# A change to a kernel

A Trainium2 kernel in raw Bass. Each change is traced through the code before it is run; then its result is given, and at the end why.

## The inputs

From the reference program:

~~~python
D_MODEL = 1024
BATCH = 1
SEQ = 256
DEPTH = 2
CHUNK = 64
Q_BLOCK = 128
EPS = 1e-6
A_HEADS = 4
A_QK_DIM = 32
A_V_DIM = 64
B_HEADS = 6
B_DIM = 64
CONV_WIDTH = 4
C_HEADS = 6
C_Q_LORA = 192
C_KV_LORA = 128
C_NOPE = 64
C_ROPE = 32
C_V_DIM = 64
ROPE_THETA = 10000.0
D_MIX = A_HEADS * A_V_DIM + B_HEADS * B_DIM + C_HEADS * C_V_DIM
IN_SIZES = (A_HEADS * A_QK_DIM, A_HEADS * A_QK_DIM, A_HEADS * A_QK_DIM, A_HEADS * A_QK_DIM, A_HEADS * A_V_DIM,
            B_HEADS * B_DIM, B_HEADS * B_DIM, B_HEADS * B_DIM, B_HEADS * B_DIM, B_HEADS, B_HEADS,
            C_Q_LORA, C_KV_LORA, C_ROPE)
IN_WIDTH = sum(IN_SIZES)
D_FF = 3584
N_EXPERTS = 8
TOP_K = 2
EXPERT_BLOCK = 256
kernel_name = "hybrid_hymba_diff_mlstm_mla_moe_block"
~~~

## The kernel

This version passes the check below. Parts that the changes do not touch are left out, as marked.

~~~python
from contextlib import ExitStack
import numpy as np
import concourse.bass as bass
from concourse import mybir
F32 = mybir.dt.float32
F32R = mybir.dt.float32r
I32 = mybir.dt.int32
U32 = mybir.dt.uint32
ALU = mybir.AluOpType
ACT = mybir.ActivationFunctionType
AX = mybir.AxisListType
P = 128
T, D, L = 256, 1024, 2
TB = T // P
KD = D // P
CHUNK, EPS = 64, 1e-6
AH, AQ, AV = 4, 32, 64
BH, BD, CW = 6, 64, 4
CH, CQL, CKV, CN, CR, CV = 6, 192, 128, 64, 32, 64
FF, NE = 3584, 8
# ... lines 21 to 27 left out
SLOTS, SW = 7, 256
FT = FF // P
STAGES = FT // 2
EARLY = SLOTS - D // SW
USES = 3 * STAGES
# ... lines 33 to 35 left out
HI = 3
WIDE = 192
SLOTS_E = 2 * SLOTS
C_ID, C_TRI, C_CAUS, C_MU, C_MK, C_IOTA, C_ROT, C_FREQ, C_SEL, C_END = 0, 128, 256, 384, 512, 640, 1152, 1184, 1185, 1193
PAIRS = 2 * T
# ... lines 41 to 62 left out
def weight_uses():
# ... lines 64 to 79 left out
    for s in range(STAGES):
# ... lines 81 to 83 left out
        uses.append(("down", 0, s))
# ... lines 85 to 88 left out
def expert_uses():
    uses = []
    for s in range(STAGES):
        uses += [("gu", s, 0), ("gu", s, 1)]
        if s:
            uses.append(("down", s - 1))
    return uses + [("down", STAGES - 1)]
def pack_weights(inputs):
# ... lines 97 to 101 left out
    for kind, a, b in weight_uses():
# ... lines 103 to 108 left out
        elif kind == "down":
# ... lines 110 to 113 left out
def pack_experts(inputs):
    uses = expert_uses()
    out = np.empty((NE, len(uses), P, KD * SW), np.float32)
    tall = {k: inputs[f"w_{k}_e"][0].reshape(NE, KD, P, STAGES, SW) for k in ("gate", "up")}
    flat = inputs["w_down_e"][0].reshape(NE, STAGES, 2, P, D)
    for i, (kind, s, *half) in enumerate(uses):
        if kind == "down":
            out[:, i].reshape(NE, P, 2, D)[...] = flat[:, s].transpose(0, 2, 1, 3)
        else:
            for g, name in enumerate(("gate", "up")):
                k = slice(half[0] * KD // 2, (half[0] + 1) * KD // 2)
# ... lines 125 to 183 left out
def build(nc, ap, out, ypairs):
# ... lines 185 to 188 left out
    expert_at = {u: i for i, u in enumerate(expert_list)}
    assert len(expert_list) == USES and USES % SLOTS_E == 0
# ... lines 191 to 196 left out
    with ExitStack() as ctx:
        def sb(name, shape, dt=F32):
            return ctx.enter_context(nc.sbuf_tensor(name, shape, dt))
        def ps(name, shape):
            return ctx.enter_context(nc.psum_tensor(name, shape, F32))
        def sem(name):
            return ctx.enter_context(nc.semaphore(name))
# ... lines 204 to 211 left out
        with nc.sbuf_tensor("ring_parts", [P, SLOTS, KD * SW], F32R) as ring_parts:
# ... lines 213 to 216 left out
        with nc.sbuf_tensor("scr_parts", [P, KD * T], F32R) as scr_parts:
            pass
        scr = sb("scr", [P, KD, T])
        with nc.sbuf_tensor("h_parts", [P, 2, KD, T], F32R) as h_parts:
            pass
        tok = sb("tok", [P, TB, D])
        mixT = sb("mixT", [P, KD, T])
        con = sb("con", [P, C_END])
# ... lines 225 to 238 stand in the diff
        lam_in = sb("lam_in", [AQ, 4, L])
        lam_pr = sb("lam_pr", [AQ, 2, L])
        lam_e = sb("lam_e", [P, 2, L])
        lam_v = sb("lam_v", [P, L, 2])
# ... lines 243 to 263 left out
        with nc.sbuf_tensor("parts", [P, ARENA], F32R) as parts:
# ... lines 265 to 319 left out
        h_hi, h_lo = h_parts[:, 0, :, :], h_parts[:, 1, :, :]
# ... lines 321 to 324 left out
        sel = cut_parts("ffn", TB, PAIRS)
        cut("ffn", KD * SW - TB * PAIRS)
        w_hi_e = [scr_parts[:, :], parts[:, 0:KD * SW], cut_parts("ffn", KD * SW)]
        assert len(w_hi_e) == HI
        x_hi, x_lo = ([h_parts[:, i, :, j * P:(j + 1) * P] for j in range(TB)] for i in range(2))
# ... lines 330 to 334 left out
        xs = cut("ffn", KD * PAIRS + PAIRS)
# ... lines 336 to 345 left out
        zero8 = cut("route", NE)
        slot = cut("route", 2 * TB)
        msq = cut("route", TB)
        rstd = cut("route", TB)
# ... lines 350 to 356 stand in the diff
        y2 = tok
        ring_at = top["ffn"]
        ring_e = [ring[:, (n_before + i) % SLOTS, :, :] for i in range(SLOTS)] + [cut("ffn", KD, SW) for _ in range(SLOTS_E - SLOTS)]
        w_lo_e = [ring_parts[:, (n_before + i) % SLOTS, :] for i in range(SLOTS)]
        w_lo_e += [parts[:, ring_at + i * KD * SW:ring_at + (i + 1) * KD * SW] for i in range(SLOTS_E - SLOTS)]
# ... lines 362 to 366 left out
        iota = con[:, C_IOTA:C_IOTA + PAIRS]
# ... lines 368 to 382 left out
        params = [(prow[a:b, i, :], src) for i, rows_ in enumerate((rows1, rows2)) for a, b, src in rows_]
# ... lines 384 to 398 left out
        landed_e = [sem(f"landed_e{i}") for i in range(SLOTS_E)]
# ... lines 400 to 444 left out
        gu_full = sem("gu_full")
        silu_done = sem("silu_done")
        act_ready = sem("act_ready")
# ... lines 448 to 452 left out
        hlo_ready = sem("hlo_ready")
        table_ready = sem("table_ready")
        sel_ready = sem("sel_ready")
        xg_full = sem("xg_full")
# ... lines 457 to 462 stand in the diff
        end_full = sem("end_full")
        y1_scaled = sem("y1_scaled")
        y_summed = sem("y_summed")
        ysq_ready = sem("ysq_ready")
        msq_ready = sem("msq_ready")
        end_rstd = sem("end_rstd")
        conv_hi = sem("conv_hi")
        conv_lo = sem("conv_lo")
        x_split = sem("x_split")
        hi_used = sem("hi_used")
# ... lines 473 to 481 left out
        KINDS = ("gate", "up", "down")
        def dense_use(kind, s):
            return 3 * s + KINDS.index(kind)
        def split_free(d):
            s, kind = divmod(d - SPLITS, 3)
            return (down_done if kind == 2 else gu_full), 2 * s + 2
        def split_after(t):
            s = t // 2 + 1
            if s == STAGES:
                return []
            return [dense_use("down", s)] if t % 2 else [dense_use("gate", s), dense_use("up", s)]
# ... lines 493 to 496 left out
        def experts(eng, name, emit, first_variant=128):
# ... lines 498 to 504 left out
            with nc.body(label("next"), valid_engines=own):
                eng.reg_add(turn, turn, 1)
                eng.br_lt(turn, NE, on_true=label("pick"), on_false=label("done"))
# ... lines 508 to 524 left out
            nc.switch_bb(label("done"))
        def blocks(n):
            return [(j, min(P, n - j * P)) for j in range((n + P - 1) // P)]
        def gate_up_of(m, u):
            w = SW if m > 32 else P
            if m == P:
                return PG[:, u % 2, 0:w], PG[:, u % 2, w:2 * w], slice(0, P), w
            return PG[0:P // 2, u % 2, 0:w], PG[P // 2:P, u % 2, 0:w], slice(P // 2, P), w
# ... lines 533 to 537 left out
        def units(n):
            bl = blocks(n)
            return [(s * len(bl) + j, s, j, m) for s in range(STAGES) for j, m in bl]
# ... lines 541 to 546 left out
        def at_unit(e, n, u):
            return e * FT + (FT + (u + 1) * (2 // len(blocks(n))))
        def at_own(e, n, u):
            return e * FT + (u + 1) * (2 // len(blocks(n)))
        def turns(n):
            bl = [(j, m) for j, m in blocks(n)]
            return [(i, j, m) for i, (j, m) in enumerate(sorted(bl, key=lambda x: x[1]))]
# ... lines 554 to 563 left out
        def _(sp):
# ... lines 565 to 573 left out
            for u, (kind, a, b) in enumerate(uses):
                if u >= SLOTS:
                    sp.wait_ge(*last_reader(*uses[u - SLOTS]))
# ... lines 577 to 582 left out
                src = ap["weights"][0:1, at:at + P * n].rearrange("o (p c) -> p (o c)", p=P)
                if n < KD * SW:
                    src = src.rearrange("p (k c) -> p k c", k=KD)
                at += P * n
                sp.dma_start(slot, src).then_inc(landed[slot_of[u]], 16)
            def expert_use(i, e):
                slot = ring_e[i % SLOTS_E].rearrange("p k c -> p (k c)")
                src = ap["experts"][bass.ds(e * (USES * P) + i * P, P), :]
                sp.dma_start(slot, src).then_inc(landed_e[i % SLOTS_E], 16)
            def last_use(i, e):
                kind, s = expert_list[(i - SLOTS_E) % USES][0:2]
                return down_done if kind == "down" else gu_full, e * FT + ((FT if i >= SLOTS_E else 0) + 2 * s + 2)
            for i in range(EARLY):
                sp.wait_ge(*last_reader(*uses[n_before - SLOTS + i]))
                expert_use(i, 0)
            sp.wait_ge(y_full, 3)
# ... lines 599 to 611 stand in the diff
            sp.wait_ge(out_done, 16 * TB)
        @block.tensor
        def _(pe):
            mm = nc.tensor.matmul
# ... lines 616 to 633 left out
            def stats(kind, n, q):
# ... lines 635 to 645 left out
                for b in range(TB):
                    last = mm(bank[:, b:b + 1], s4[:, b * P:(b + 1) * P], ones[:, 0:1], start=True, stop=True)
# ... lines 648 to 651 left out
                for b in range(TB):
                    last = mm(bank[:, b * P:(b + 1) * P], ones[:, :], diag[:, b, :], start=True, stop=True)
# ... lines 654 to 679 left out
            def split_product(out_, w, x, c, first, last):
                c = slice(c, c + P)
# ... lines 682 to 696 left out
            def down_tile(t):
                d = dense_use("down", t // 2)
                pe.wait_ge(split_lo, d + 1)
                for k in range(KD):
                    last = split_product(Yk[:, k, :], d % SPLITS, (act_hi[:, t % 2, :], act_lo[:, t % 2, :]),
                                         t % 2 * D + k * P, t == 0 and k % 2 == 0, t == FT - 1)
                return last
            def mixer(l):
# ... lines 705 to 726 left out
                def a_unit(h, b):
# ... lines 728 to 730 left out
                    r = slice(AQ * h, AQ * (h + 1))
# ... lines 732 to 838 left out
                for i in range(4):
                    bank = take_sc((("rot", i), l))
                    src = qall[CN:CN + CR, 2 * i:2 * i + 2, :].rearrange("p h t -> p (h t)") if i < 3 else zT[CN:CN + CR, :]
                    n = 2 * T if i < 3 else T
                    mm(bank[CN:CN + CR, 0:n], rot, src, start=True, stop=True).then_inc(sc_full, 1)
# ... lines 844 to 888 left out
                for h in range(BH):
# ... lines 890 to 897 left out
                    r = slice(BD * (h % 2), BD * (h % 2) + BD)
# ... lines 899 to 944 left out
                for c in range(D // SW):
                    s = slot("out", c)
                    for j in range(2):
                        for k in range(KD):
                            last = mm(Yk[:, 2 * c + j, :], ring[:, s, k, j * P:(j + 1) * P], mixT[:, k, :],
# ... lines 950 to 974 left out
            for t in range(FT + 1):
                if t < FT:
                    if t >= 2:
                        pe.wait_ge(act_ready, t - 1)
                    gu_tile(t).then_inc(gu_full, 1)
                if t == 3:
                    ada_columns(ADA_DENSE)
                if t >= 1:
                    pe.wait_ge(act_ready, t)
# ... lines 984 to 1005 left out
            for b in range(TB):
                last = mm(bank[:, b * NE:(b + 1) * NE], s4[:, b * P:(b + 1) * P], strip_sum, start=True, stop=True)
# ... lines 1008 to 1020 left out
            for k in range(KD):
                f = slice(k * P, (k + 1) * P)
# ... lines 1023 to 1028 left out
            pe.sem_inc(ye_ready, 2)
            def landed_unit(e, *unit):
                i = expert_at[unit]
                pe.wait_ge(landed_e[i % SLOTS_E], e * (16 * USES // SLOTS_E) + 16 * (i // SLOTS_E + 1))
                return ring_e[i % SLOTS_E].rearrange("p k c -> p (k c)")
            def turn(e, n, u, m):
                pe.wait_ge(act_ready, at_unit(e, n, u))
                if u >= 2:
                    pe.wait_ge(at_ready, at_own(e, n, u - 2))
                r, width = gate_up_of(m, u)[2:]
                for f in range(width // P):
                    last = mm(tr[u % 2][:, f * P:(f + 1) * P], actK[r, u % 2, f * P:(f + 1) * P], ident[r, :],
# ... lines 1041 to 1046 stand in the diff
                        pe.wait_ge(act_ready, at_unit(e, n, s - 2))
                    bank = PG[:, s % 2, :]
                    width = gate_up_of(n, s)[3]
                    for k in range(KD):
                        for i in range(P // n):
                            last = mm(bank[i * n:(i + 1) * n, 0:width], xe[:, k, 0:n],
                                      w[k // 4][:, k % 4, i * width:(i + 1) * width], start=(k == 0), stop=(k == KD - 1))
                    last.then_inc(gu_full, 2)
                def down(s):
                    w = landed_unit(e, "down", s).rearrange("p (f c) -> p f c", f=2)
                    pe.wait_ge(at_ready, at_own(e, n, s))
                    if s == 0:
                        pe.wait_ge(ye_ready, e * 2 + 2)
                    for f in range(2):
                        for o, c, width in outputs(0, n):
                            last = mm(o, actT[:, s % 2, f, 0:n], w[:, f, c:c + width],
                                      start=(s == 0 and f == 0), stop=(s == STAGES - 1 and f == 1))
                    last.then_inc(down_done, 2)
                for i in range(STAGES + 2):
                    if i < STAGES:
                        gate_up(i)
                    if 1 <= i <= STAGES:
# ... lines 1069 to 1085 stand in the diff
                        for k in range(KD // 2):
# ... lines 1087 to 1092 stand in the diff
                            last = mm(bank[:, 0:n], lo[:, k, i // 2, i % 2, :], h_parts[:, 0, h * KD // 2 + k, 0:n],
                                      start=False, stop=(h == 1 and k == KD // 2 - 1), skip_group_check=True)
                    if h == 1:
                        last.then_inc(gu_full, 2)
                def down_rest(s):
                    w = landed_unit(e, "down", s).rearrange("p (f c) -> p f c", f=2)
                    pe.wait_ge(act_ready, e * FT + FT + 2 * s + 2)
                    if s == 0:
                        pe.wait_ge(ye_ready, e * 2 + 2)
                    for f in range(2):
                        for o, c, width in outputs(1, n - P):
                            last = mm(o, wide_act[:, f, P:n], w[:, f, c:c + width],
                                      start=(s == 0 and f == 0), stop=(s == STAGES - 1 and f == 1))
                    last.then_inc(down_done, 1)
                def down_part(s, a, w, opens=False, closes=False):
                    w = w.rearrange("p (f c) -> p f c", f=2)
                    for f in range(2):
                        for o, c, width in outputs(0, P):
                            last = mm(o, a[:, s % 2, f, :], w[:, f, c:c + width],
                                      start=(opens and s == 0 and f == 0), stop=(closes and s == STAGES - 1 and f == 1))
                    return last
                def down(s):
                    q = expert_at["down", s]
                    hi_ready(e, q)
                    pe.wait_ge(at_ready, e * FT + 2 * s + 2)
                    down_part(s, at_hi, w_hi_e[q % HI], opens=True)
# ... lines 1119 to 1136 stand in the diff
                step = 2 // len(bl)
                def gate_up_part(s, h, x, w, opens=False, closes=False):
                    w = w.rearrange("p (k c) -> p k c", k=KD // 2)
                    for i, j, m in bl:
                        bank = PG[:, (s * len(bl) + i) % 2, :]
                        for k in range(KD // 2):
                            last = mm(bank, x[j][:, h * KD // 2 + k, :], w[:, k, :],
                                      start=(opens and k == 0), stop=(closes and k == KD // 2 - 1))
# ... lines 1145 to 1166 stand in the diff
                        u = s * len(bl) + i
                        for f in range(2):
                            for o, c, width in outputs(j, m):
                                last = mm(o, a[:, u % 2, f, :], w[:, f, c:c + width],
                                          start=(opens and s == 0 and f == 0), stop=(closes and s == STAGES - 1 and f == 1))
                        if closes:
                            last.then_inc(down_done, step)
                    return last
                def down(s):
                    q = expert_at["down", s]
                    if s == 0:
                        pe.wait_ge(ye_ready, e * 2 + 2)
                    hi_ready(e, q)
                    pe.wait_ge(at_ready, at_own(e, n, s * len(bl) + len(bl) - 1))
                    down_part(s, at_hi, w_hi_e[q % HI], opens=True)
                    down_part(s, at_lo, w_hi_e[q % HI]).then_inc(hi_used, 1)
                    lo_ready(e, q)
                    down_part(s, at_hi, w_lo_e[q % SLOTS_E], closes=True)
                for s in range(STAGES + 1):
                    if s < STAGES:
                        gate_up(s)
                    if s:
                        down(s - 1)
                    if s < STAGES:
                        for i, j, m in bl:
                            turn(e, n, s * len(bl) + i, m)
            def expert(e, n):
                pe.wait_ge(xe_ready, e + 1)
# ... lines 1195 to 1207 left out
        def _(act_e):
# ... lines 1209 to 1236 left out
            def mixer(l):
# ... lines 1238 to 1339 left out
                run(mixT[:, 0:2, :], bank.rearrange("p (a t) -> p a t", a=2), ACT.Copy, scale=gd[:, l:l + 1]).then_inc(free, 1)
                bank, free = tr_item("mt3")
                run(mixT[:, 6:8, :], bank.rearrange("p (a t) -> p a t", a=2), ACT.Copy).then_inc(free, 1)
            ae.dma_start(con[:, :], ap["consts"]).then_inc(x_in, 16)
            ae.dma_start(tok[:, :, :], ap["x"][0].rearrange("(b p) d -> p b d", p=P)).then_inc(x_in, 16)
            with nc.allow_non_contiguous_dma(reason="a few hundred single parameters, once"):
                for dst, src in params:
                    ae.dma_start(dst, src).then_inc(param_in, 16)
# ... lines 1348 to 1376 left out
            for i in range(2):
                k = slice(i * KD // 2, (i + 1) * KD // 2)
# ... lines 1379 to 1382 left out
            for t in range(FT):
                ae.wait_ge(gu_full, t + 1)
                if t >= 2:
                    ae.wait_ge(act_ready, t - 1)
# ... lines 1387 to 1391 left out
            squares_post(1, down_done, FT)
# ... lines 1393 to 1406 left out
            for k in range(0, KD, 2):
                ae.wait_ge(xg_full, k + 1)
                run(xs[:, k * PAIRS:(k + 1) * PAIRS], xg_banks[k], ACT.Copy).then_inc(xs_ready, 1)
            for b in range(TB):
                ae.sem_inc(y_stored[b], 16)
            ae.wait_ge(table_ready, 1)
            ae.wait_ge(xs_ready, KD)
            def silu(e, n, u, m):
                gate, up, r, width = gate_up_of(m, u)
                ae.wait_ge(gu_full, at_unit(e, n, u))
# ... lines 1417 to 1425 stand in the diff
            def turned_hi(e, n, u, m):
                ae.wait_ge(tp_full, at_own(e, n, u))
                if u >= 2:
                    ae.wait_ge(down_done, at_unit(e, n, u - 2))
                run(at_hi[:, u % 2, :, 0:m], turned_of(m, u), ACT.Copy).then_inc(athi_ready, 2 // len(blocks(n)))
# ... lines 1431 to 1437 stand in the diff
                def evict(s):
                    ae.wait_ge(gu_full, e * FT + FT + 2 * s + 2)
                    for i, pair in enumerate((PG, TRB)):
                        last = run(wide_lo[:, 2 * i:2 * i + 2, 0:n], pair[:, :, n:2 * n], ACT.Copy)
                    last.then_inc(low_copied, 1)
                    ae.wait_ge(act_ready, e * FT + FT + 2 * s + 1)
# ... lines 1444 to 1451 stand in the diff
                    elif s < STAGES - 1:
                        weights_hi(e, expert_at["gu", s + 1, 0])
                    evict(s)
                    if 0 < s < STAGES - 1:
                        weights_hi(e, expert_at["gu", s + 1, 1])
                    weights_hi(e, expert_at["down", s])
# ... lines 1458 to 1465 stand in the diff
                    while done < min(3 * s + 5, USES):
                        weights_hi(e, done)
                        done += 1
                    for i, j, m in bl:
                        turned_hi(e, n, s * len(bl) + i, m)
                    if done < USES:
                        weights_hi(e, done)
                        done += 1
# ... lines 1474 to 1479 stand in the diff
                for j, m in blocks(n):
                    for piece, c, width in outputs(j, m):
                        if c < D // 2:
                            last = run(yeK[0:m, j, c:c + width], piece, ACT.Copy)
                last.then_inc(ye_ready, 1)
                ae.wait_ge(ye_ready, e * 2 + 4)
                start = ae.value_load(first[0:1, bass.ds(e, 1)], min_val=0, max_val=PAIRS)
                for j, m in blocks(n):
# ... lines 1488 to 1493 stand in the diff
                run(y1[:, b, :], y1[:, b, :], ACT.Copy, scale=gt2[:, b, 0:1]).then_inc(y1_scaled, 1)
            for b in range(TB):
                ae.wait_ge(y_summed, b + 1)
                run(mixT[:, 4 * b:4 * b + 4, :].rearrange("p k t -> p (k t)"), y2[:, b, :], ACT.Square,
                    accum_out=msq[:, b:b + 1]).then_inc(ysq_ready, 1)
        @block.vector
        def _(ve):
# ... lines 1501 to 1515 left out
            def mean(kind, n):
                bank, free = tr_item(kind, n, "partial")
                V.tensor_copy(s4[:, :], bank[:, 0:T]).then_inc(free, 1)
# ... lines 1519 to 1521 left out
                for b in range(TB):
                    last = V.tensor_scalar(diag[:, b, :], ident, root_[:, b:b + 1], None, ALU.mult)
# ... lines 1524 to 1545 left out
            def ada(third):
# ... lines 1547 to 1551 left out
                m = slice(g * KD, (g + 1) * KD)
# ... lines 1553 to 1561 left out
            def mixer(l):
# ... lines 1563 to 1632 left out
                G = slice(0, BH)
                zero = scr[G, 7, :]
                mark(V.scalar_tensor_tensor(g_f[G, :], g_f[G, :], 0.0, g_e[G, :], ALU.min, ALU.subtract))
# ... lines 1636 to 1644 left out
                V.tensor_scalar(g_m[G, :], g_m[G, :], -1.0, None, ALU.mult).then_inc(gates_ready, 1)
# ... lines 1646 to 1748 left out
                V.tensor_copy(mixT[:, 5, :], bank[:, T:2 * T]).then_inc(free, 1)
# ... lines 1750 to 1787 left out
            for l in range(L):
                mark(V.tensor_tensor(lam_v[:, l, 1:2], lam_e[:, 1, l:l + 1], lam_e[:, 0, l:l + 1], ALU.subtract))
# ... lines 1790 to 1801 left out
            def split(d):
                ve.wait_ge(split_hi, d + 1)
                V.tensor_tensor(w_lo[d % SPLITS],
                                ring[:, slot_of[slot_of_dense(d)], :, :].rearrange("p k c -> p (k c)"),
                                w_hi[d % SPLITS].bitcast(F32), ALU.subtract).then_inc(split_lo, 1)
            for i in range(2):
                k = slice(i * KD // 2, (i + 1) * KD // 2)
                ve.wait_ge(h_hi_ready, i + 1)
                V.tensor_tensor(h_lo[:, k, :], hT[:, k, :], h_hi[:, k, :].bitcast(F32), ALU.subtract).then_inc(h_lo_ready, 1)
            for d in range(3):
                split(d)
            for t in range(FT):
# ... lines 1814 to 1820 left out
                V.tensor_tensor(act_lo[:, t % 2, :], act[:, t % 2, :], act_hi[:, t % 2, :].bitcast(F32),
                                ALU.subtract).then_inc(act_ready, 1)
# ... lines 1823 to 1832 left out
            V.tensor_copy(s4[:, :], bank[:, 0:T]).then_inc(free, 1)
# ... lines 1834 to 1843 left out
            V.tensor_tensor(gt2[:, :, 0:1], mx8[:, :, 1:2], mx8[:, :, 0:1], ALU.subtract).then_inc(gap_ready, 1)
# ... lines 1845 to 1852 left out
            for q in range(4):
                o = slice((q % 2) * 512, (q % 2 + 1) * 512)
                ve.wait_ge(htok_ready, q + 1)
                V.tensor_tensor(htok_lo[:, q // 2, o], Y[:, q, :], htok_hi[:, q // 2, o].bitcast(F32),
                                ALU.subtract).then_inc(hlo_ready, 1)
# ... lines 1858 to 1862 left out
            mark(V.tensor_tensor(upto, upto, total, ALU.subtract))
# ... lines 1864 to 1884 left out
            ve.sem_inc(table_ready, 1)
# ... lines 1886 to 1892 left out
            for k in range(1, KD, 2):
                ve.wait_ge(xg_full, k + 1)
                V.tensor_copy(xs[:, k * PAIRS:(k + 1) * PAIRS], xg_banks[k]).then_inc(xs_ready, 1)
            def gated(e, n, u, m):
                gate, up, r, width = gate_up_of(m, u)
                ve.wait_ge(silu_done, at_unit(e, n, u))
                V.tensor_tensor(actK[r, u % 2, 0:width], up, sgK[r, u % 2, 0:width],
                                ALU.mult).then_inc(act_ready, 2 // len(blocks(n)))
            def weights_lo(e, q):
                ve.wait_ge(conv_hi, e * USES + q + 1)
                V.tensor_tensor(w_lo_e[q % SLOTS_E], ring_e[q % SLOTS_E].rearrange("p k c -> p (k c)"),
                                w_hi_e[q % HI].bitcast(F32), ALU.subtract).then_inc(conv_lo, 1)
            def turned_lo(e, n, u, m):
# ... lines 1906 to 1908 left out
                V.tensor_tensor(at_lo[:, u % 2, :, 0:m], turned_of(m, u), at_hi[:, u % 2, :, 0:m].bitcast(F32),
                                ALU.subtract).then_inc(at_ready, 2 // len(blocks(n)))
            def turned_whole(e, n, u, m):
                ve.wait_ge(tp_full, at_own(e, n, u))
# ... lines 1913 to 1930 stand in the diff
                        ve.wait_ge(at_ready, e * FT + 2 * s)
                    for f, pair in enumerate((PG, TRB)):
                        last = V.tensor_tensor(wide_gu[:, f, :, 0:n], pair[:, :, 0:n], wide_lo[:, 2 * f:2 * f + 2, 0:n], ALU.add)
                    last.then_inc(act_ready, 1)
                    ve.wait_ge(silu_done, e * FT + FT + 2 * s + 2)
                    V.tensor_tensor(wide_act[:, :, 0:n], wide_act[:, :, 0:n], wide_gu[:, :, 0, 0:n],
                                    ALU.mult).then_inc(act_ready, 1)
                    ve.wait_ge(athi_ready, e * FT + 2 * s + 2)
                    V.tensor_tensor(at_lo[:, s % 2, :, :], wide_act[:, :, 0:P], at_hi[:, s % 2, :, :].bitcast(F32),
                                    ALU.subtract).then_inc(at_ready, 2)
                def down_lo(s):
                    ve.wait_ge(down_done, e * FT + FT + 2 * s + 1)
                    weights_lo(e, expert_at["down", s])
                for q in range(HI):
                    weights_lo(e, q)
                for s in range(STAGES):
                    if s == 0:
                        weights_lo(e, expert_at["gu", 1, 1])
                    else:
                        down_lo(s - 1)
                        if s < STAGES - 1:
                            weights_lo(e, expert_at["gu", s + 1, 0])
                    gated_wide(s)
                    if 0 < s < STAGES - 1:
                        weights_lo(e, expert_at["gu", s + 1, 1])
# ... lines 1956 to 1968 stand in the diff
                for s in range(STAGES):
                    for i, j, m in bl:
                        gated(e, n, s * len(bl) + i, m)
                    while done < min(3 * s + 5, USES):
                        weights_lo(e, done)
                        done += 1
                    for i, j, m in bl:
                        turned_lo(e, n, s * len(bl) + i, m)
                    if done < USES:
                        weights_lo(e, done)
# ... lines 1979 to 1984 stand in the diff
                for j, m in blocks(n):
                    for piece, c, width in outputs(j, m):
# ... lines 1987 to 1992 stand in the diff
            for b in range(TB):
                ve.wait_ge(y1_scaled, b + 1)
                ve.wait_ge(y_back[b], 32)
                V.scalar_tensor_tensor(y2[:, b, :], y2[:, b, :], gt2[:, b, 3:4], y1[:, b, :], ALU.mult,
# ... lines 1997 to 2013 left out
        def _(po):
            G = nc.gpsimd
            def roots(name, n):
                G.tensor_tensor(rs[:, MS[name], 0:n], ms[:, MS[name], 0:n], half[:, 0:n], ALU.pow).then_inc(rstd_ready, 1)
            def norm_roots(kind, n):
                po.wait_ge(*tr_done(kind, n, "total"))
                G.tensor_tensor(root_[:, :], meps[:, :], half[:, 0:TB], ALU.pow).then_inc(rstd_ready, 1)
            def update(n):
                for k in range(KD // 2):
                    po.wait_ge(upd_ready, KD * n + k + 1)
                    G.tensor_tensor(xT[:, k, :], xT[:, k, :], scr[:, k, :], ALU.add).then_inc(x_upd, 1)
            def mixer(l):
                for b in range(TB):
                    po.wait_ge(*pj_done(f"lat{b}", l))
                G.tensor_copy(latn[:, :, 320:352], lat[:, :, LATW - CR:LATW]).then_inc(kr_ready, 1)
                po.wait_ge(mean_ready, 3 * l + 1)
                po.wait_ge(kr_ready, l + 1)
                roots(("c", l), 4)
                R = slice(CN, CN + CR)
                cs = cos[R, :].rearrange("p (o t) -> p o t", o=1)
                po.wait_ge(*pj_done("uq1", l))
                po.wait_ge(*pj_done("uq2", l))
                po.wait_ge(rope_set, 2)
                po.wait_ge(rstd_ready, RS[("c", l)] + 1)
                G.tensor_tensor(qcos[R, 0:CH, :], qall[R, :, :], cs.to_broadcast([CR, CH, T]), ALU.mult).then_inc(qcos_ready, 1)
                G.tensor_tensor(qcos[R, CH, :], zT[R, :], cos[R, :], ALU.mult).then_inc(qcos_ready, 1)
                po.wait_ge(*sc_done("rot", 3, l))
                po.wait_ge(qcos_ready, 2 * (l + 1))
                G.tensor_copy(kall[R, :, :], kro[R, :].rearrange("p (o t) -> p o t", o=1).to_broadcast([CR, CH, T])).then_inc(rope_done, 1)
                po.wait_ge(obt_tanh, l + 1)
                po.wait_ge(rope_done, l + 1)
                G.tensor_scalar(obt, obt, 1.0, 0.5, ALU.add, ALU.mult).then_inc(obt_ready, 1)
                po.wait_ge(mean_ready, 3 * l + 2)
                roots(("a", l), 8)
                po.wait_ge(mean_ready, 3 * l + 3)
                roots(("b", l), 12)
            G.memset(ones[:, :], 1.0).then_inc(const_set, 1)
            G.memset(half[:, :], -0.5).then_inc(const_set, 1)
            G.memset(ccol[:, :, :], 0.0).then_inc(const_set, 1)
            G.memset(wr[:, :, NE:32], 0.0).then_inc(const_set, 1)
            po.wait_ge(const_set, 4)
# ... lines 2055 to 2063 left out
            po.wait_ge(y_full, 3)
            G.memset(xs[:, KD * PAIRS:], 0.0).then_inc(pad_zero, 1)
            po.wait_ge(pad_zero, 1)
            po.wait_ge(xs_ready, KD)
            po.wait_ge(table_ready, 1)
            with po.Fori(0, NE) as e:
# ... lines 2070 to 2076 stand in the diff
            for b in range(TB):
                po.wait_ge(y_stored[b], 16 * NE + 16)
            for b in range(TB):
                for c, to in enumerate((y1, y2)):
                    po.indirect_dma_start(to[:, b, :], None, ypairs[0:PAIRS, :],
                                          bass.IndirectOffsetOnAxis(row_of[:, 2 * b + c:2 * b + c + 1], 0)).then_inc(y_back[b], 16)
            for b in range(TB):
                po.wait_ge(msq_ready, b + 1)
                G.tensor_tensor(rstd[:, b:b + 1], msq[:, b:b + 1], half[:, 0:1], ALU.pow).then_inc(end_rstd, 1)
# ... lines 2086 to 2088 left out
def kernel(**inputs):
# ... lines 2090 to 2100 left out
    ypairs = nc.dram_tensor("ypairs", (PAIRS + T, D), F32, kind="Internal").ap()
# ... lines 2102 to 2104 left out
~~~

## The check

Each version is built for the chip and then run in the instruction-level simulator with its race detector on. The run must end, and the outputs must be finite and agree with the reference within bounds. A version can fail by a data race, a semaphore race, a deadlock, NaN or inf, wrong values, a read of memory that it has not written, or a refusal by the build. The simulator fills memory that was never written with NaN and refuses most reads of bytes that still belong to an earlier tile. The race detector takes semaphore waits and drains, with what follows from them, as order. Queue order serves between TensorE's matmuls and transposes, except in the row-tile case below; on another engine it does not order a compute instruction's write after an earlier compute instruction's read, whatever the distance. It also counts as data races, when nothing orders them, two engines on one PSUM bank and 32-partition quadrant, reads included; two matmuls from different row tiles of one tiling mode into one bank and quadrant; and two Pool instructions in which different Q7 cores both read or both write the same 16 partitions, the cores being counted from each operand's start partition. A wait on an engine's compute instruction covers its earlier compute instructions. Most reads of SBUF or PSUM bytes last written under another tensor's name are refused, padding included.

## Change 1, to the kernel above

~~~diff
--- before.py
+++ after.py
@@ -225,14 +225,15 @@
         ones = sb("ones", [P, P])
         pcol = sb("pcol", [P, 2, P])
         ccol = sb("ccol", [P, KD, 32])
-        s4 = sb("s4", [P, T])
+        strip = sb("strip", [P, 2 * T])
+        s4 = strip[:, 0:T]
         with nc.sbuf_tensor("arow_parts", [P, 2 * SW], F32R) as arow_parts:
             pass
         arow = sb("arow", [P, 2, SW])
         prow = arow[:, :, 0:P]
         meps = sb("meps", [P, TB])
         root_ = sb("root_", [P, TB])
-        diag = sb("diag", [P, TB, P])
+        diag = strip[:, T:2 * T].rearrange("p (b t) -> p b t", b=TB)
         mod = sb("mod", [P, 2 * L, 24])
         gs = sb("gs", [P, 2 * L, KD])
         gg = sb("gg", [P, 2 * L, KD])
@@ -350,7 +351,7 @@
         wide_lo = con[:, C_TRI:C_TRI + 4 * WIDE].rearrange("p (b t) -> p b t", b=4)
         wide_gu = shaped(rope[:, 0:4 * WIDE], 2, 2, WIDE)
         wide_act = wide_gu[:, :, 1, :]
-        xe = mixT
+        xe = strip[:, :].rearrange("p (k t) -> p k t", k=KD)
         yeK = hT.rearrange("p k t -> p (k t)").rearrange("p (b d) -> p b d", b=TB)
         htok_hi, htok_lo = (h_parts[:, i, :, :].rearrange("p k t -> p (k t)").rearrange("p (b d) -> p b d", b=TB) for i in range(2))
         y1 = scr.rearrange("p k t -> p (k t)").rearrange("p (b d) -> p b d", b=TB)
@@ -457,6 +458,7 @@
         xs_ready = sem("xs_ready")
         pad_zero = sem("pad_zero")
         xe_ready = sem("xe_ready")
+        xr_ready = sem("xr_ready")
         y_stored = [sem(f"y_stored{i}") for i in range(TB)]
         y_back = [sem(f"y_back{i}") for i in range(TB)]
         diag8_ready = sem("diag8_ready")
@@ -599,13 +601,20 @@
             with sp.Fori(0, NE - 1) as e:
                 for i in range(EARLY, USES):
                     sp.wait_ge(*last_use(i, e))
+                    if SLOTS_E <= i < SLOTS_E + HI:
+                        sp.wait_ge(conv_hi, e * USES + (i - SLOTS_E + 1))
                     expert_use(i, e)
                 for i in range(EARLY):
                     sp.wait_ge(*last_use(i, e + 1))
                     expert_use(i, e + 1)
             for i in range(EARLY, USES):
                 sp.wait_ge(*last_use(i, NE - 1))
+                if SLOTS_E <= i < SLOTS_E + HI:
+                    sp.wait_ge(conv_hi, (NE - 1) * USES + (i - SLOTS_E + 1))
                 expert_use(i, NE - 1)
+            for i in range(HI):
+                sp.wait_ge(*last_use(i, NE))
+                sp.sem_inc(landed_e[i], 16)
             for b in range(TB):
                 sp.wait_ge(out_ready, b + 1)
                 sp.dma_start(out[0][b * P:(b + 1) * P, :], y1[:, b, :]).then_inc(out_done, 16)
@@ -1041,6 +1050,7 @@
                               start=True, stop=True)
                 last.then_inc(tp_full, 2 // len(blocks(n)))
             def expert_whole(e, n):
+                pe.sem_inc(hi_used, USES)
                 def gate_up(s):
                     w = [landed_unit(e, "gu", s, h).rearrange("p (k c) -> p k c", k=KD // 2) for h in range(2)]
                     if s >= 2:
@@ -1069,17 +1079,15 @@
                         turn(e, n, i - 1, n)
                     if i >= 2:
                         down(i - 2)
-                pe.sem_inc(hi_used, USES)
             def hi_ready(e, q):
                 pe.wait_ge(conv_hi, e * USES + q + 1)
             def lo_ready(e, q):
                 pe.wait_ge(conv_lo, e * USES + q + 1)
             def expert_wide(e, n):
                 banks = [PG[:, 0, :], PG[:, 1, :], tr[0], tr[1]]
-                def gate_up_half(s, h):
+                def gate_up_high(s, h):
                     q = expert_at["gu", s, h]
                     hi = w_hi_e[q % HI].rearrange("p (k g f c) -> p k f g c", k=KD // 2, g=2, f=2)
-                    lo = w_lo_e[q % SLOTS_E].rearrange("p (k g f c) -> p k f g c", k=KD // 2, g=2, f=2)
                     hi_ready(e, q)
                     for i, bank in enumerate(banks):
                         both = bank[:, 0:2 * n].rearrange("p (v t) -> p v t", v=2)
@@ -1087,6 +1095,9 @@
                             last = mm(both, hi[:, k, i // 2, i % 2, :], h_parts[:, :, h * KD // 2 + k, 0:n],
                                       start=(h == 0 and k == 0), stop=False, skip_group_check=True)
                     last.then_inc(hi_used, 1)
+                def gate_up_low(s, h):
+                    q = expert_at["gu", s, h]
+                    lo = w_lo_e[q % SLOTS_E].rearrange("p (k g f c) -> p k f g c", k=KD // 2, g=2, f=2)
                     lo_ready(e, q)
                     for i, bank in enumerate(banks):
                         for k in range(KD // 2):
@@ -1119,18 +1130,21 @@
                     down_part(s, at_lo, w_hi_e[q % HI]).then_inc(hi_used, 1)
                     lo_ready(e, q)
                     down_part(s, at_hi, w_lo_e[q % SLOTS_E], closes=True).then_inc(down_done, 1)
-                pe.wait_ge(x_split, e * 4 + 4)
-                for s in range(STAGES + 1):
+                pe.wait_ge(x_split, e * 6 + 6)
+                gate_up_high(0, 0)
+                gate_up_high(0, 1)
+                gate_up_low(0, 0)
+                gate_up_low(0, 1)
+                for s in range(1, STAGES + 1):
                     if s < STAGES:
-                        if s:
-                            pe.wait_ge(act_ready, e * FT + FT + 2 * s - 1)
-                        gate_up_half(s, 0)
-                    if s:
-                        down_rest(s - 1)
+                        pe.wait_ge(act_ready, e * FT + FT + 2 * s - 1)
+                        gate_up_high(s, 0)
+                        gate_up_low(s, 0)
+                    down_rest(s - 1)
                     if s < STAGES:
-                        gate_up_half(s, 1)
-                    if s:
-                        down(s - 1)
+                        gate_up_high(s, 1)
+                        gate_up_low(s, 1)
+                    down(s - 1)
                 pe.sem_inc(tp_full, FT)
             def expert_split(e, n):
                 bl = turns(n)
@@ -1145,22 +1159,30 @@
                         if closes:
                             last.then_inc(gu_full, step)
                     return last
+                def gate_up_high(s, h):
+                    q = expert_at["gu", s, h]
+                    hi_ready(e, q)
+                    gate_up_part(s, h, x_hi, w_hi_e[q % HI], opens=(h == 0))
+                    gate_up_part(s, h, x_lo, w_hi_e[q % HI]).then_inc(hi_used, 1)
+                def gate_up_low(s, h):
+                    q = expert_at["gu", s, h]
+                    lo_ready(e, q)
+                    gate_up_part(s, h, x_hi, w_lo_e[q % SLOTS_E], closes=(h == 1))
                 def gate_up(s):
                     for i, j, m in bl:
                         u = s * len(bl) + i
                         if u >= 2:
                             pe.wait_ge(act_ready, at_unit(e, n, u - 2))
-                    for h in range(2):
-                        q = expert_at["gu", s, h]
-                        hi_ready(e, q)
-                        if s == 0 and h == 0:
-                            pe.wait_ge(x_split, e * 4 + 2)
-                        gate_up_part(s, h, x_hi, w_hi_e[q % HI], opens=(h == 0))
-                        if s == 0 and h == 0:
-                            pe.wait_ge(x_split, e * 4 + 4)
-                        gate_up_part(s, h, x_lo, w_hi_e[q % HI]).then_inc(hi_used, 1)
-                        lo_ready(e, q)
-                        gate_up_part(s, h, x_hi, w_lo_e[q % SLOTS_E], closes=(h == 1))
+                    if s == 0:
+                        pe.wait_ge(x_split, e * 6 + (6 if n == P else 8))
+                        gate_up_high(s, 0)
+                        gate_up_high(s, 1)
+                        gate_up_low(s, 0)
+                    else:
+                        gate_up_high(s, 0)
+                        gate_up_low(s, 0)
+                        gate_up_high(s, 1)
+                    gate_up_low(s, 1)
                 def down_part(s, a, w, opens=False, closes=False):
                     w = w.rearrange("p (f c) -> p f c", f=2)
                     for i, j, m in bl:
@@ -1417,9 +1439,9 @@
                 if u >= 2:
                     ae.wait_ge(act_ready, at_unit(e, n, u - 2))
                 run(sgK[r, u % 2, 0:width], gate, ACT.Silu).then_inc(silu_done, 2 // len(blocks(n)))
-            def weights_hi(e, q):
+            def weights_hi(e, q, not_first=True):
                 ae.wait_ge(landed_e[q % SLOTS_E], e * (16 * USES // SLOTS_E) + 16 * (q // SLOTS_E + 1))
-                if q >= HI:
+                if q >= HI or not_first:
                     ae.wait_ge(hi_used, e * USES + (q - HI + 1))
                     ae.wait_ge(conv_lo, e * USES + (q - HI + 1))
                 run(w_hi_e[q % HI], ring_e[q % SLOTS_E].rearrange("p k c -> p (k c)"), ACT.Copy).then_inc(conv_hi, 1)
@@ -1431,7 +1453,7 @@
             def expert_whole(e, n):
                 for u, s, j, m in units(n):
                     silu(e, n, u, m)
-                ae.sem_inc(conv_hi, USES)
+                ae.sem_inc(conv_hi, USES - HI)
                 ae.sem_inc(athi_ready, FT)
                 ae.sem_inc(low_copied, STAGES)
             def expert_wide(e, n):
@@ -1444,8 +1466,6 @@
                     run(wide_gu[:, :, 0, 0:n], wide_gu[:, :, 0, 0:n], ACT.Silu).then_inc(silu_done, 2)
                     ae.wait_ge(act_ready, e * FT + FT + 2 * s + 2)
                     run(at_hi[:, s % 2, :, :], wide_act[:, :, 0:P], ACT.Copy).then_inc(athi_ready, 2)
-                for q in range(HI):
-                    weights_hi(e, q)
                 for s in range(STAGES):
                     if s == 0:
                         weights_hi(e, expert_at["gu", 1, 1])
@@ -1458,8 +1478,7 @@
             def expert_split(e, n):
                 bl = turns(n)
                 done = HI + 1
-                for q in range(done):
-                    weights_hi(e, q)
+                weights_hi(e, HI)
                 for s in range(STAGES):
                     for i, j, m in bl:
                         silu(e, n, s * len(bl) + i, m)
@@ -1474,6 +1493,8 @@
                 ae.sem_inc(low_copied, STAGES)
             def expert(e, n):
                 (expert_whole if n < P else expert_split if n % P == 0 else expert_wide)(e, n)
+                for q in range(HI):
+                    weights_hi(e + 1, q)
                 ae.wait_ge(down_done, e * FT + 2 * FT)
                 for b in range(TB):
                     ae.wait_ge(y_stored[b], e * 16 + 16)
@@ -1488,6 +1509,8 @@
                     ae.dma_start(ypairs[bass.ds(start + j * P, m), :], yeK[0:m, j, :]).then_inc(y_stored[j], 16)
                 if len(blocks(n)) == 1:
                     ae.sem_inc(y_stored[1], 16)
+            for q in range(HI):
+                weights_hi(0, q, not_first=False)
             experts(ae, "act", expert)
             for b in range(TB):
                 ae.wait_ge(y_back[b], 32)
@@ -1913,18 +1936,21 @@
                 if u >= 2:
                     ve.wait_ge(down_done, at_unit(e, n, u - 2))
                 V.tensor_copy(actT[:, u % 2, :, 0:m], turned_of(m, u)).then_inc(at_ready, 2 // len(blocks(n)))
+            def tokens_split(e):
+                ve.wait_ge(xr_ready, e + 1)
+                c = slice(0, WIDE)
+                V.tensor_copy(h_parts[:, 0, :, c], mixT[:, :, c]).then_inc(x_split, 2)
+                ve.wait_ge(x_split, e * 6 + 4)
+                V.tensor_tensor(h_parts[:, 1, :, c], mixT[:, :, c], h_parts[:, 0, :, c].bitcast(F32),
+                                ALU.subtract).then_inc(x_split, 2)
             def expert_whole(e, n):
+                ve.sem_inc(conv_lo, USES)
+                ve.sem_inc(x_split, 2)
                 for u, s, j, m in units(n):
                     gated(e, n, u, m)
                     turned_whole(e, n, u, m)
-                ve.sem_inc(conv_lo, USES)
-                ve.sem_inc(x_split, 4)
             def expert_wide(e, n):
-                ve.wait_ge(xe_ready, e + 1)
-                V.tensor_copy(h_parts[:, 0, :, 0:n], xe[:, :, 0:n]).then_inc(x_split, 2)
-                ve.wait_ge(x_split, e * 4 + 2)
-                V.tensor_tensor(h_parts[:, 1, :, 0:n], xe[:, :, 0:n], h_parts[:, 0, :, 0:n].bitcast(F32),
-                                ALU.subtract).then_inc(x_split, 2)
+                ve.sem_inc(x_split, 2)
                 def gated_wide(s):
                     ve.wait_ge(low_copied, e * STAGES + (s + 1))
                     if s:
@@ -1956,13 +1982,14 @@
                 down_lo(STAGES - 1)
             def expert_split(e, n):
                 bl = turns(n)
-                ve.wait_ge(xe_ready, e + 1)
-                for i, j, m in bl:
-                    V.tensor_copy(x_hi[j], xe[:, :, j * P:(j + 1) * P]).then_inc(x_split, 2 // len(bl))
-                ve.wait_ge(x_split, e * 4 + 2)
-                for i, j, m in bl:
-                    V.tensor_tensor(x_lo[j], xe[:, :, j * P:(j + 1) * P], x_hi[j].bitcast(F32),
-                                    ALU.subtract).then_inc(x_split, 2 // len(bl))
+                if n > WIDE:
+                    c = slice(WIDE, n)
+                    V.tensor_copy(h_parts[:, 0, :, c], mixT[:, :, c]).then_inc(x_split, 1)
+                    ve.wait_ge(x_split, e * 6 + 7)
+                    V.tensor_tensor(h_parts[:, 1, :, c], mixT[:, :, c], h_parts[:, 0, :, c].bitcast(F32),
+                                    ALU.subtract).then_inc(x_split, 1)
+                else:
+                    ve.sem_inc(x_split, 2)
                 done = HI + 1
                 for q in range(done):
                     weights_lo(e, q)
@@ -1979,6 +2006,7 @@
                         done += 1
             def expert(e, n):
                 (expert_whole if n < P else expert_split if n % P == 0 else expert_wide)(e, n)
+                tokens_split(e + 1)
                 ve.wait_ge(down_done, e * FT + 2 * FT)
                 for b in range(TB):
                     ve.wait_ge(y_stored[b], e * 16 + 16)
@@ -1987,6 +2015,8 @@
                         if c >= D // 2:
                             last = V.tensor_copy(yeK[0:m, j, c:c + width], piece)
                 last.then_inc(ye_ready, 1)
+            ve.sem_inc(x_split, 2)
+            tokens_split(0)
             experts(ve, "dve", expert)
             def halves(banks):
                 return [(banks[i], slice(i * 512, (i + 1) * 512)) for i in range(2)]
@@ -2070,7 +2100,12 @@
                 start = po.value_load(first[0:1, bass.ds(e, 1)], min_val=0, max_val=PAIRS)
                 po.wait_ge(gu_full, e * FT + FT)
                 src = xs[:, bass.ds(start, KD * PAIRS)].rearrange("p (k s) -> p k s", k=KD)
-                G.tensor_copy(xe[:, :, :], src[:, :, 0:T]).then_inc(xe_ready, 1)
+                po.wait_ge(x_split, e * 6 + 2)
+                G.tensor_copy(xe, src[:, :, 0:P // 2]).then_inc(xe_ready, 1)
+                G.tensor_copy(mixT[:, :, :], src[:, :, 0:T]).then_inc(xr_ready, 1)
+            po.sem_inc(xr_ready, 1)
+            po.wait_ge(x_split, 6 * NE + 6)
+            po.wait_ge(conv_hi, USES * NE + HI)
             po.wait_ge(down_done, FT * NE + FT)
             for k in range(KD):
                 G.tensor_scalar(diag8[:, k, :], ident, gg[:, 3, k:k + 1], None, ALU.mult).then_inc(diag8_ready, 1)
~~~

### Trace

1. The diff, in order:
   - `strip` [P, 512] now holds `s4`, `diag` and the new `xe` [P, 8, 64].
   - New semaphore `xr_ready`.
   - SP gets `conv_hi` guards before uses 14..16, and three final increments of `landed_e`.
   - PE: `hi_used` moves to the head of `expert_whole`, and gate/up is divided into high and low parts.
   - PE waits on `x_split` become 6e+6 or 6e+8.
   - ACT: `weights_hi` for q=0..2 is prefetched one expert ahead. `conv_hi` in the whole form becomes USES-HI.
   - DVE: `tokens_split` is issued one expert ahead, and `x_split` counts 6 per expert.
   - Pool: two copies, `xe` and `mixT`, then a trailing `po.sem_inc(xr_ready, 1)` and tail waits.

2. Shapes and space. `s4` is 256 words, `diag` 256, and `xe` 8*64 = 512 words per partition, exactly `strip`. All three are views of one tensor, so no foreign-name read arises there. `expert_whole` takes n<128; `P // n` and `gate_up_of` fit 32 and 64, inside 64 columns. No net space is added.

3. Do old readers of `strip` outlive the first `xe` write? Pool waits `xs_ready` KD and `table_ready` first. The routing matmuls on `s4` feed that table, so they are finished. Pool may access SBUF, and both copies are float32.

4. `conv_hi` count, with USES=42 and HI=3. The prologue gives 3. A split expert adds q=3..41 (39) and then 3; whole adds 39 by `sem_inc` and then 3. Before expert e it is 42e+3, and the tail wait 42*8+3 = 339 is reached. `landed_e[i]` adds 48 per expert. SP's final +16 meets `weights_hi(8, q)`, which waits 8*48+16. SP first waits for the last readers of uses 28..30, so the earlier DMAs have landed. The count does not deadlock.

5. Ring reuse. Use 14 overwrites slot 0, which ACT read for q=0. `sp.wait_ge(conv_hi, e * USES + 1)` closes that read even for a whole expert, which PE readers alone would not.

6. `mixT` and `h_parts` reuse. Pool at e waits `x_split` 6e+2. Expert e-1 starts at 6e, and its variant adds 2, so that value includes its extra columns. `tokens_split(e+1)` waits `xr_ready` e+2, after Pool's wait on `gu_full` (e+1)*28+28, so all gate/up reads of `h_parts` by expert e are over. Both are ordered, provided each count means what it says.

7. Does each count mean that? On DVE at e=0: `ve.sem_inc(x_split, 2)` gives 2, `tensor_copy` gives 4, and the wait for 4 passes. Then `tensor_tensor` into `h_parts[:, 1]` carries `.then_inc(x_split, 2)`. Nothing in `tokens_split` waits on that last increment. `expert_wide` begins with a standalone `ve.sem_inc(x_split, 2)`. The Trainium skill's PSUM page says a sequencer-only increment waits only for dispatch of prior engine instructions, not their completion. So 4+2 = 6 can come from the standalone increment. PE's `pe.wait_ge(x_split, e * 6 + 6)` can therefore be met while the low part is still being written. The opening lines of `experts` are left out; no printed wait separates the two.

8. A middle turn, e=3: `tokens_split(4)` leaves 28 plus an outstanding 2. DVE then waits `down_done` and `y_stored` and issues evictions. None of those waits depends on that subtraction. The next variant's standalone 2 can again make 30 = 4*6+6. Variant use depends on the data, so this instance is possible, not certain. For n=P the `else: ve.sem_inc(x_split, 2)` has the same form.

9. Pool's end needs no particular variant. At e=7 the code runs `G.tensor_copy(mixT[:, :, :], src[:, :, 0:T]).then_inc(xr_ready, 1)` with `xr_ready` at 7. After the loop comes `po.sem_inc(xr_ready, 1)` with no printed wait or drain between. The intended values are 8 by the copy and 9 by the increment. `tokens_split(7)` executes `ve.wait_ge(xr_ready, 8)`. The standalone increment can make 8 while the copy is in flight. DVE then reads `mixT` that Pool is still writing, and the wait can be met by either increment.

10. The `hi_used` move. A split expert's last `down` increments `hi_used` on an `at_lo` matmul, then waits `conv_lo` and issues closing matmuls. The next whole expert waits only `xe_ready` and then runs `pe.sem_inc(hi_used, USES)`. Pool's wait covers gate/up, not this last down. ACT's `weights_hi(e+1, 2)` waits `hi_used` (e+1)*42, which (e+1)*42-1+42 can satisfy early. The old position at the end followed waits that depended on later work. This has the same kind of ambiguity.

11. The `conv_lo` increment at the head of `expert_whole` raises the same question. DVE has waited `down_done` for the previous expert, whose PE used every low part, so all earlier `conv_lo` increments are finished. That one closes. ACT's `conv_hi` increment follows silu waits on `act_ready`, which cover the prefetched conversions, and closes too.

12. The final `weights_hi(8, q)` reads slots 0..2 through `ring_e`. If expert 7 was not whole, DVE last wrote those bytes through `ring_parts` for uses 28..30, which is a foreign-name read. It depends on expert 7's size and comes late.

13. Ranking: the ambiguous counts on `x_split`, `hi_used` and `xr_ready` come first, the last of them regardless of variant. The late name conflict is conditional. The expected failure is a semaphore race; the residual doubt is the left-out dispatch code and whether the simulator completes a standalone increment only after earlier engine work.

Verdict before the run: it fails with a semaphore race (chance of passing: 30 in 100).

### Result

The version failed with a semaphore race.

~~~text
SemaphoreRace: DVE (I-15533) increments semaphore 203:x_split from 18 to 20 and is not ordered after PE (I-17737)'s wait for it >= 18, which can be met by DVE (I-15994) (incremented it to 18) and also by this update: on hardware the wait may pass after either.
~~~

## Trying a fix

Steps 7 and 8 found it: `tokens_split(2)`'s subtraction takes `x_split` to 18, the variant's `sem_inc` to 20, and PE's wait takes either. DVE must await the subtraction; `tokens_split` serves every variant. Steps 9, 10 and 12 name `xr_ready`, `hi_used` and the final ring read, mended too.

~~~diff
--- before.py
+++ after.py
@@ -615,5 +615,5 @@
             for i in range(HI):
                 sp.wait_ge(*last_use(i, NE))
-                sp.sem_inc(landed_e[i], 16)
+                expert_use(i, NE - 1)
             for b in range(TB):
                 sp.wait_ge(out_ready, b + 1)
@@ -1051,4 +1051,5 @@
                 last.then_inc(tp_full, 2 // len(blocks(n)))
             def expert_whole(e, n):
+                pe.wait_ge(hi_used, e * USES)
                 pe.sem_inc(hi_used, USES)
                 def gate_up(s):
@@ -1944,4 +1945,5 @@
                 V.tensor_tensor(h_parts[:, 1, :, c], mixT[:, :, c], h_parts[:, 0, :, c].bitcast(F32),
                                 ALU.subtract).then_inc(x_split, 2)
+                ve.wait_ge(x_split, e * 6 + 6)
             def expert_whole(e, n):
                 ve.sem_inc(conv_lo, USES)
@@ -2104,4 +2106,5 @@
                 G.tensor_copy(xe, src[:, :, 0:P // 2]).then_inc(xe_ready, 1)
                 G.tensor_copy(mixT[:, :, :], src[:, :, 0:T]).then_inc(xr_ready, 1)
+            po.wait_ge(xr_ready, NE)
             po.sem_inc(xr_ready, 1)
             po.wait_ge(x_split, 6 * NE + 6)
~~~

Each new wait counts increments already issued by its own engine: 6e+6, 42e and 8. None can deadlock, and each later increment is now ordered after the counted ones. The final reload keeps the 16 per slot, writes the bytes under the ring's name and reads rows inside the packed weights. Left-out code and the prefetch's overlap with older arena contents remain the main risk, so a pass is likely but not sure. Chance of passing: 77 in 100.

The patched version read memory that it had not written, or went out of bounds.

~~~text
RuntimeError: Attempt to read data for sbuf tensor mixT (id: 14) accessed memory that's potentially conflicting with
  - h_parts (line 220, 
~~~

### A second try, on top of the first

The `x_split` race is gone; a fault it hid shows. The message is cut after `h_parts`. `h_parts` is opened and closed just before `tok` and `mixT`, whose 2048 words each refill its 4096, so `h_parts[:, 1]` lies on `mixT` and each `tokens_split` subtracts in place. Pool rewrites `mixT` for experts 0 to 7 only. The change's trailing `po.sem_inc(xr_ready, 1)` then releases `tokens_split(8)` with no rewrite, and its copy reads bytes that `tokens_split(7)` wrote under `h_parts`. Pool has to write `mixT` once more, after expert 7's gate/up reads and variant increment, as the loop does, and count `xr_ready` on that write. A memset suffices, because no expert uses the result; the `x_split` wait also orders it after copy 7.

~~~diff
--- before.py
+++ after.py
@@ -2106,6 +2106,7 @@
                 G.tensor_copy(xe, src[:, :, 0:P // 2]).then_inc(xe_ready, 1)
                 G.tensor_copy(mixT[:, :, :], src[:, :, 0:T]).then_inc(xr_ready, 1)
-            po.wait_ge(xr_ready, NE)
-            po.sem_inc(xr_ready, 1)
+            po.wait_ge(gu_full, FT * NE + FT)
+            po.wait_ge(x_split, 6 * NE + 2)
+            G.memset(mixT[:, :, :], 0.0).then_inc(xr_ready, 1)
             po.wait_ge(x_split, 6 * NE + 6)
             po.wait_ge(conv_hi, USES * NE + HI)
~~~

`gu_full` reaches 252 and `x_split` reaches 50 before DVE waits for `xr_ready` at 9, so nothing deadlocks. The memset follows every read of the old low parts and gives `tokens_split(8)` finite bytes under the right name. Its output on `tok` is replaced by the gathers after the wait for 54. A further fault in the tail or in left-out code could still be hidden, yet a pass is more likely. Chance of passing: 82 in 100.

The patched version passed the check.

The pass confirms both cures: DVE's variant increment now follows the counted subtraction, and `tokens_split(8)` reads bytes written under `mixT`; the patched version was not run on a chip. The `hi_used` wait and the ring reload were never tested alone, so neither is proven needed. Each variant now starts behind the subtraction, and SP reloads three expert 7 slices. Against the second fault the memset only satisfies the check's name rule: no expert uses what `tokens_split(8)` makes, so its stale input would change no result. Leaving out `tokens_split(8)`, with the tail waits adjusted, would be another place to mend.

## Why change 1 failed

For a wait for at least a count, an uncounted increment is safe if ordered after the wait or after the increments it counted. The Trainium skill's PSUM page says that a sequencer-only increment awaits only dispatch of earlier engine work, so the variant's increment had neither order. Before the change, `x_split` rose in a wide or split expert only by engine instructions, and the next expert's rose behind `xe_ready`, thus behind `gu_full`.

The second rule is the check's: most reads of bytes last written under another tensor's name are refused. Formerly each split of tokens followed its own Pool copy.

By that page a chip could be harmed by the first fault too: PE could multiply by whole tokens where the low parts are not yet written. Whether the timing occurs is not run.

The trace in hindsight. The forecast of a semaphore race was right. Steps 7 and 8 decided it and hold. The report came at e=2, which fits earlier experts taking another form; that is only inferred, since expert sizes are not printed. The result settles that the check does not order a standalone increment after an earlier compute instruction of its engine that has been neither waited for nor drained.

Steps 9 and 10 named further ambiguities, which no run reported. The patched version has neither: `xr_ready` gets its last count from a `G.memset` behind `x_split` at `6 * NE + 2`, and `hi_used` is raised in the whole form only after `e * USES` is reached. Step 12's condition is gone as well, since `expert_use(i, NE - 1)` rewrites the slots under the ring's name; whether it would have struck depends on expert 7's size.

The trace missed the second fault. Step 6 checked the order of `mixT` and `h_parts` but not that they share bytes, and step 9 weighed the trailing increment of `xr_ready` as a race without asking what `tokens_split(8)` would then read. Unlike step 12's conflict, that one needs no particular expert size. Steps 7, 8 and 10 rest partly on left-out lines.

To carry over. Where a branch balances a semaphore with a standalone increment, check, for each wait that the increment could meet without being counted, that it is ordered after that wait or after the increments that the wait counts. A wait by the same engine for those increments, placed before the standalone one, gives the second order. Where a prefetch runs one turn past the last, check that its input was last written under the name it is read by.
